# A change to a kernel

A Trainium2 kernel in Tile. Each change is traced through the code before it is run; then its result is given, and at the end why.

## The inputs

From the reference program:

~~~python
D_MODEL = 1024
BATCH = 1
SEQ = 256
DEPTH = 2
GRID_W = 64
CTX_LEN = 256
NORM_EPS = 1e-6
ML_WIDTH = D_MODEL
ML_HEADS = 4
ML_HD = ML_WIDTH // ML_HEADS
ML_CHUNK = 64
ML_M_INIT = -1e30
LRU_WIDTH = D_MODEL
LRU_BLOCKS = 16
LRU_BD = LRU_WIDTH // LRU_BLOCKS
LRU_CONV = 4
LRU_C = 8.0
RW_WIDTH = D_MODEL
RW_HD = 64
RW_HEADS = RW_WIDTH // RW_HD
RW_DECAY_RANK = 64
RW_ICLR_RANK = 64
RW_GATE_RANK = 128
RW_DECAY_SCALE = math.exp(-0.5)
RW_LN_EPS = 64e-5
FFN_HIDDEN = -(-8 * D_MODEL // (3 * 256)) * 256
N_BRANCHES = 3
RW_SPLITS = (RW_WIDTH, RW_WIDTH, RW_WIDTH, 2 * RW_DECAY_RANK, 2 * RW_ICLR_RANK, RW_GATE_RANK)
RW_SEG = 3 * RW_WIDTH + 2 * RW_DECAY_RANK + 2 * RW_ICLR_RANK + RW_GATE_RANK
IN_NAMES = ('ml_q', 'ml_k', 'ml_v', 'ml_o', 'ml_i', 'ml_f', 'lru_x', 'lru_gate', 'rw', 'merge')
IN_SPLITS = (ML_WIDTH, ML_WIDTH, ML_WIDTH, ML_WIDTH, 2 * ML_HEADS, 2 * ML_HEADS, LRU_WIDTH, LRU_WIDTH, RW_SEG, N_BRANCHES * D_MODEL)
IN_WIDTH = sum(IN_SPLITS)
~~~

The reference program's inputs, by name, type and shape:

~~~text
x: float32 [1, 256, 1024]
c: float32 [1, 1024]
ctx: float32 [1, 256, 1024]
c_ctx: float32 [1024]
w_mod: float32 [2, 1024, 6144]
b_mod: float32 [2, 6144]
norm1_w: float32 [2, 1024]
norm2_w: float32 [2, 1024]
w_in: float32 [2, 1024, 12688]
ml_ig_b: float32 [2, 2, 4]
ml_fg_b: float32 [2, 2, 4]
ml_norm_w: float32 [2, 1024]
lru_conv_w: float32 [2, 4, 1024]
lru_conv_b: float32 [2, 1024]
lru_gr_w: float32 [2, 2, 16, 64, 64]
lru_gr_b: float32 [2, 2, 1024]
lru_gi_w: float32 [2, 2, 16, 64, 64]
lru_gi_b: float32 [2, 2, 1024]
lru_lambda: float32 [2, 2, 1024]
rw_mu: float32 [2, 3456]
rw_decay0: float32 [2, 2, 1024]
rw_decay_up: float32 [2, 2, 64, 1024]
rw_iclr0: float32 [2, 2, 1024]
rw_iclr_up: float32 [2, 2, 64, 1024]
rw_gate_up: float32 [2, 128, 1024]
rw_k_k: float32 [2, 1024]
rw_k_a: float32 [2, 1024]
rw_r_k: float32 [2, 1024]
rw_ln_w: float32 [2, 1024]
rw_ln_b: float32 [2, 1024]
out_ml: float32 [2, 1024, 1024]
out_lru: float32 [2, 1024, 1024]
out_rw: float32 [2, 1024, 1024]
w_out: float32 [2, 1024, 1024]
w_ffn_in: float32 [2, 1024, 5632]
w_ffn_out: float32 [2, 2816, 1024]
final_norm_w: float32 [1024]
~~~

## The kernel

This version passes the check below. Parts that the changes do not touch are left out, as marked.

~~~python
import math
from contextlib import ExitStack
import numpy as np
import concourse.bacc as bacc
import concourse.bass as bass
import concourse.tile as tile
from concourse import mybir
from concourse.bass_utils import run_bass_kernel_spmd
F32 = mybir.dt.float32
F32R = mybir.dt.float32r
AF = mybir.ActivationFunctionType
ALU = mybir.AluOpType
# ... lines 13 to 15 left out
L = 2
D = 1024
KC = 8
S = 256
T = 512
# ... lines 21 to 24 left out
MLH = 4
CH = 32
# ... lines 27 to 42 stand in the diff
HK = [2, 4]
MG = [[0, 0], [0, 0]]
# ... lines 45 to 47 left out
WX = 14
ST = 1
# ... lines 50 to 57 stand in the diff
    ("k_k", 8), ("k_a", 8), ("r_k", 8), ("ln_w", 8), ("ln_b", 8), ("ml_norm", 8),
    ("ifb", 2),
# ... lines 60 to 81 left out
NBLK = len(B_IN)
# ... lines 83 to 105 left out
    sm = np.ones((128, S), np.float32)
# ... lines 107 to 123 left out
    vecs = np.zeros((L, 128, NVEC), np.float32)
# ... lines 125 to 127 left out
    wA = np.empty((L, NBLK, 128, 1024), np.float32)
# ... lines 129 to 189 left out
class KB:
    def __init__(self, tc, es, A):
        self.tc, self.nc, self.A, self.es = tc, tc.nc, A, es
        self.sd = "left"
        self.cst = self.pool("cst", 1)
        self.pw = self.pool("pw", 2)
        self.ps = self.pool("ps", 2, space=PSUM)
        self.dr = self.pool("dr", 2, space=DRAM)
        nc = self.nc
        c = self.cst.tile([128, NCST], F32, name="cst")
        nc.scalar.dma_start(out=c, in_=A["cst"])
        self.c = {n: c[:, o:o + k] for n, (o, k) in COFF.items()}
        self.ident = self.c["ident"]
        self.cost, self.cols, self.done = 0.0, 0.0, set()
        self.wx, self.nraw = None, 0
        self.now, self.free, self.locks = 0.0, {"V": 0.0, "S": 0.0}, set()
        self.one = self.cst.tile([128, 1], F32, name="one")
# ... lines 207 to 209 left out
    def pool(self, name, bufs, es=None, **kw):
        return (es or self.es).enter_context(self.tc.tile_pool(name=name, bufs=bufs, **{**({} if "space" in kw else {"reuse_waits": "tile"}), **kw}))
    def psum(self, tag, shape, bufs=None):
        return self.ps.tile(shape, F32, name=tag, tag=tag, bufs=bufs)
    def mm(self, n=T):
        return self.psum("mm", [128, n], 2)
    def sm(self, shape):
        return self.psum("sm", shape, 2)
# ... lines 218 to 224 left out
    def mmul(self, out, lhsT, rhs, start=True, stop=True, quads=False):
        self.nc.tensor.matmul(out, lhsT, rhs, start=start, stop=stop)
        m, n = 1, 1
        for v in lhsT.shape[1:]:
            m *= v
# ... lines 230 to 236 stand in the diff
            c = 10 + 0.5 * n
# ... lines 238 to 244 stand in the diff
        r = ("pe", self.cost + sw, self.cols)
# ... lines 246 to 263 stand in the diff
        with self.tc.manual_schedule(engines={eng.PE, eng.SP, eng.DVE, eng.Activation, eng.Pool}):
            i = None
            while live:
                if i is None:
                    ok = [x for x in live if can(x[2])]
                    ready = [x for x in ok if x[1] <= self.now]
                    if not ready:
                        self.now = min(x[1] for x in ok)
                        continue
# ... lines 273 to 279 stand in the diff
                    if light:
                        i = light[0]
                    elif fill in ready:
                        if sum(c for _, c in recent) < cols + (HYS if burst else -HYS):
                            i = fill
                        burst = i is fill
# ... lines 286 to 292 stand in the diff
                    live.remove(i)
# ... lines 294 to 317 stand in the diff
                    i[2] = v[0]
                i = None
    def split(self, hi, lo, x):
# ... lines 321 to 325 left out
    def rawtile(self):
        self.nraw += 1
        if self.wx is not None and self.nraw % (self.wxn + 2) >= 2:
            return self.wx.tile([128, 1024], F32, name="wx", tag="wx", bufs=self.wxn)
        return self.pw.tile([128, 1024], F32, name="wraw", tag="wraw", bufs=2)
    def more(self, es, n):
# ... lines 332 to 340 stand in the diff
            hi, lo = (self.pw.tile([128, 512], F32R, name=x, tag=x, bufs=3) for x in ("whi", "wlo"))
        else:
            hi, lo = (pool.tile([128, 512], F32R, name=x, bufs=4) for x in ("vhi", "vlo"))
        self.split(hi[:, 0:n], lo[:, 0:n], raw[:, 512 * i:512 * i + n])
        return [x.rearrange("p (k c) -> p k c", c=128) for x in (hi, lo)]
    def wload(self, src, n=1024):
        raw = self.wraw(src, n)
# ... lines 348 to 351 left out
    def gemm(self, ps, w, a, t0=0, n=T, start=True, stop=True, koff=0, nk=KC):
# ... lines 353 to 359 left out
    def gemm2(self, pss, blocks, a, t0=0, hooks=None, pool=None, mid=None, raws=None):
# ... lines 361 to 386 left out
    def products(self, jobs, h):
        raw = [self.wraw(self.A["wA"][j[0]]) for j in jobs[:2]]
        w = {}
        self.stores = []
        def part(n, i, first=False):
            hi, lo = (self.pw.tile([128, 512], F32R, name=x, tag=x, bufs=3) for x in ("whi", "wlo"))
# ... lines 393 to 402 stand in the diff
            if store:
                self.stores.append(store)
# ... lines 405 to 411 stand in the diff
            ps = self.mm()
            for k in range(KC):
                if k % 4 == 0:
                    yield ("until", ("w", w_id, 2 * n + k // 4))
                for i, (x, y) in enumerate(((0, 1), (0, 0), (1, 0))):
# ... lines 417 to 429 stand in the diff
    def params(self, l):
        nc = self.nc
        v = self.cst.tile([128, NVEC], F32, name="vecs", tag="vecs", bufs=1)
        nc.scalar.dma_start(out=v, in_=self.A["vecs"][l])
# ... lines 434 to 441 left out
        self.hka, self.omka, self.hnw = d[:, 86:94], d[:, 94:102], d[:, 102:110]
# ... lines 443 to 454 left out
    def rw_pools(self, es):
        self.re = self.pool("re", 1, es, side=self.sd)
        self.rl = self.pool("rl", 1, es, side=self.sd)
    def shifted(self, ps, j, ns, out):
        nc = self.nc
# ... lines 460 to 469 stand in the diff
        return self.pw.tile([128, T], F32, name="stage", tag="stage", bufs=SB)
    def low_gemm(self, l, h, hooks=None, mid=None, raws=None):
        ps = self.two()
        pss = [ps[:, 0], ps[:, 1]]
        self.gemm2(pss, [(l, BLK[n]) for n in ("dd", "ad")], h, hooks=hooks, mid=mid, raws=raws)
        return pss
    def rw_low(self, l, pss):
        nc = self.nc
        V, SC = nc.vector, nc.scalar
        re, rl = self.re, self.rl
        self.low = {}
        for i, n in enumerate(("dd", "ad")):
            x, xd = (re.tile([128, T], F32, name=t, tag=t) for t in (("kap", "th"), ("bp", "ah"))[i])
# ... lines 483 to 489 stand in the diff
            self.low[n] = []
            for d, (a, b) in enumerate(((x, xd), (xd, x))):
# ... lines 492 to 502 stand in the diff
        def take(ps):
# ... lines 504 to 516 stand in the diff
    def rw_gate(self, l, t0):
        nc = self.nc
        self.gate = self.dr.tile([128, KC, T], F32, name="gate")
        yield ("until", ("gd", l))
# ... lines 521 to 547 stand in the diff
        pd = self.pd[q] = self.dr.tile([128, 3, 2, T], F32, name="pd", bufs=4)
        def job(j, i, n, m, ts):
            def take(ps):
                x = self.stage()
                yield from self.shifted(ps[:, ts:], m, (T - ts) // S, x[:, ts:])
# ... lines 553 to 561 left out
    def rw_prep(self, l, u, ctx_out):
        nc = self.nc
        V, G, SC = nc.vector, nc.gpsimd, nc.scalar
        rl, re = self.rl, self.re
        q, s = u // 2, u % 2
        yo = bool(s or ctx_out)
# ... lines 568 to 570 left out
        yield ("until", ("load", l, u))
        if u > 2:
            yield ("until", ("chain", l, u - 3))
        k, r, v, w = self.loaded.pop(u)
        kap = re.tile([128, 2, S], F32, name="kap")
# ... lines 576 to 592 stand in the diff
            for d in range(2):
                c = slice(256 * m + 128 * d, 256 * m + 128 * d + 128)
                self.mmul(ps[:, d], w[0][:, c], x[d][:, ts], True, False)
                self.mmul(ps[:, d], w[1][:, c], x[d][:, ts], False, True)
            return ps
        def wtanh(j, zw):
            p = 2 * q + j
# ... lines 600 to 664 stand in the diff
                        for hd in range(2):
                            R, o = slice(64 * hd, 64 * hd + 64), 64 * (hd ^ j)
                            self.mmul(pss[j][o:o + 64, c, 0:n], bks[j][R, d, c], kr[R, j, d, c, 0:n], quads=True)
                    yield self.took(0.0)
# ... lines 669 to 675 stand in the diff
                    b = 64 * x + 32 - 32 * j
                    nc.sync.dma_start(out=sc1[x, j].rearrange("q s t -> s q t"), in_=Am[b:b + 32, j, :, :, 0:32].rearrange("p d c t -> p (d c) t"))
# ... lines 678 to 717 stand in the diff
            if not j:
                w = self.rw_aux(l, 2 * q + 1)
            bk = yield from rows(j, x)
            bks.append(bk)
# ... lines 722 to 780 stand in the diff
        self.nc.sync.dma_start(out=x, in_=self.A["aux"][l, p])
        return x
    def rw_load(self, l, ctx_out):
        nc, re = self.nc, self.re
# ... lines 785 to 802 left out
    def rw_solve(self, l, u, Am, sc1):
        nc, G, re = self.nc, self.nc.gpsimd, self.re
        if u:
            yield ("until", ("solve", l, u - 1))
        yield ("wait", DMW)
        N = re.tile([64, 32, 32], F32, name="N")
        nc.sync.dma_start(out=N, in_=sc1.rearrange("x h q s t -> (x h q) s t"))
        yield ("wait", DML)
        et = re.tile([64, 256], F32, name="et")
        for i in range(1, 31):
# ... lines 813 to 821 stand in the diff
        nc.sync.dma_start(out=sc2.rearrange("x h q s t -> (x h q) s t"), in_=N)
        yield ("wait", DML)
        for hd in range(2):
# ... lines 825 to 831 stand in the diff
        V, G, SC = nc.vector, nc.gpsimd, nc.scalar
        rl, re = self.rl, self.re
        yield ("until", ("prep", l, n))
        yield ("until", ("solve", l, n))
        u = self.unit.pop(n)
        yo = bool(n % 2 or ctx_out)
# ... lines 838 to 841 left out
        kr, Am, bkT, PL, UV = (u[x] for x in ("kr", "Am", "bkT", "PL", "UV"))
        Sp = self.state if s else None
        yo = bool(s or ctx_out)
        HJ = [(hd, j) for hd in range(2) for j in range(2)]
        R = [slice(64 * hd, 64 * hd + 64) for hd in range(2)]
        def X(hd, j):
            return R[hd ^ j]
        def U(hd, j):
            b = 64 * (hd ^ j) + 32 - 32 * j
            return slice(b, b + 32)
        def Q(hd, j):
            return slice(64 * hd + 32 * j, 64 * hd + 32 * j + 32)
        Y = rl.tile([128, 8, 64], F32, name="Y", bufs=2) if yo else None
        def tokens(i):
            x = self.psum("xy", [128, 2, 64], 1)
            one = i == 0 and Sp is None
            for d in range(2):
# ... lines 859 to 865 stand in the diff
        for i in range(8):
            last = s == 1 and i == 7
            y = None
            if Sp is not None:
                for d in range(2):
                    for hd, j in HJ:
                        self.mmul(x[U(hd, j), d], kr[R[hd], j, d, i, 0:32], Sp[R[hd], j, d], start=False, stop=d == 1)
# ... lines 873 to 883 stand in the diff
                self.locks.add("sc")
                y = self.psum("sc", [128, 2, 64], 1)
                if Sp is not None:
                    for d in range(2):
# ... lines 888 to 894 stand in the diff
                for hd, j in HJ:
                    self.mmul(us[U(hd, j), j, d], Am[U(hd, j), j, d, i, 0:32], xs[U(hd, j), d])
            yield self.took()
# ... lines 898 to 942 stand in the diff
        V, G, SC = nc.vector, nc.gpsimd, nc.scalar
        re = self.rl
        q, s = u // 2, u % 2
# ... lines 946 to 968 stand in the diff
        for c in range(8):
            for hd in range(2):
                R = slice(64 * hd, 64 * hd + 64)
                self.mmul(yt[R, :, 32 * c:32 * c + 32], Y[:, c], self.ident[:, R])
        yield self.took()
# ... lines 974 to 985 stand in the diff
        nc = self.nc
        c = self.cst.tile([128, KC, 2], F32, name="cT")
        nc.sync.dma_start(out=c, in_=self.A["cT"])
# ... lines 989 to 992 left out
        return self.cst.tile([128, NMOD, 2], F32, name="modv", tag="modv", bufs=2)
# ... lines 994 to 1025 left out
    def norm_sum(self, x, k, t0, t1=T, pool=None, eng=None):
# ... lines 1027 to 1037 left out
    def norm_root(self, t0, t1=T):
        for _ in self.norm_steps(t0, t1):
            pass
    def norm_steps(self, t0, t1=T):
        nc = self.nc
        V, G = nc.vector, nc.gpsimd
# ... lines 1044 to 1052 left out
        G.tensor_tensor(out=r[:, b0:b1], in0=r[:, b0:b1], in1=self.mhalf.broadcast_to([128, b1 - b0]), op=ALU.pow)
# ... lines 1054 to 1057 left out
    def norm(self, x, t0, t1, new, scale, shift, hh, hl, perm=False, ks=range(KC)):
        nc = self.nc
        V, G, SC = nc.vector, nc.gpsimd, nc.scalar
# ... lines 1061 to 1089 left out
    def spill(self, t0, out, func=None, scale=1.0):
        def take(ps):
            x = self.stage()
            if func is not None or scale != 1.0:
# ... lines 1094 to 1100 stand in the diff
        def take(ps):
            x = self.stage()
            self.nc.scalar.activation(out=x[:, t0:], in_=ps[:, t0:], func=func, scale=scale)
# ... lines 1104 to 1109 left out
        V = nc.vector
# ... lines 1111 to 1117 left out
        V.tensor_tensor(out=z, in0=e, in1=den, op=ALU.mult)
        V.tensor_tensor(out=z2, in0=z, in1=z, op=ALU.mult)
# ... lines 1120 to 1123 left out
        V.tensor_tensor(out=acc, in0=acc, in1=z, op=ALU.mult)
        V.tensor_scalar(e, lam, -1.0, 0.0, ALU.mult, ALU.max)
        V.scalar_tensor_tensor(out=acc, in0=acc, scalar=2.0, in1=e, op0=ALU.mult, op1=ALU.add)
# ... lines 1127 to 1130 left out
        V, G, SC = nc.vector, nc.gpsimd, nc.scalar
        l1 = self.l1
        t0 = 0 if ctx_out else S
        a = l1.tile([128, 2, 2, T], F32, name="la")
        th = l1.tile([128, 2, 2, T], F32, name="lth")
# ... lines 1136 to 1177 left out
        SC.activation(out=th.rearrange(f), in_=th.rearrange(f), func=AF.Sqrt)
# ... lines 1179 to 1195 left out
        V, SC = nc.vector, nc.scalar
        i, f, e, lf, Fc, G, on = (self.m2.tile([128, T], F32, name=f"W{x}", bufs=MB)[0:36] for x in ("00", "10", "01", "11", "02", "12", "03"))
# ... lines 1198 to 1202 left out
        SC.activation(out=e, in_=f, func=AF.Abs)
        SC.activation(out=e, in_=e, func=AF.Exp, scale=-1.0)
        SC.activation(out=e, in_=e, func=AF.Ln, bias=1.0)
        V.scalar_tensor_tensor(out=lf, in0=f, scalar=0.0, in1=e, op0=ALU.min, op1=ALU.subtract)
# ... lines 1207 to 1215 left out
        V.tensor_tensor(out=i, in0=i, in1=Fc, op=ALU.subtract)
        scan(G, i, ALU.max, -1e30)
        V.tensor_tensor(out=f, in0=Fc, in1=G, op=ALU.add)
# ... lines 1219 to 1228 left out
        SC.activation(out=self.em, in_=tp[:, 1], func=AF.Exp, scale=-1.0)
    def ml_head(self, l, hd, src, ctx_out, yd):
        nc = self.nc
        V, G, SC = nc.vector, nc.gpsimd, nc.scalar
        m1, m2 = self.m1, self.m2
        t0 = 0 if ctx_out else S
# ... lines 1235 to 1251 left out
        for sb in range(4):
# ... lines 1253 to 1256 left out
            for d in range(2):
                W = m2.tile([128, T], F32, name=f"W{d}{sb}", bufs=MB)
# ... lines 1259 to 1270 left out
        src = [[[0], [0, 1], [0, 1, 2], [0, 1, 2, 3]], [[0, 1], [1], [0, 1, 2, 3], [0, 1, 3]]]
# ... lines 1272 to 1334 left out
        V, SC = nc.vector, nc.scalar
# ... lines 1336 to 1353 left out
        eng = mybir.EngineType
# ... lines 1355 to 1615 left out
_INS = ["xT", "cT", "vecs", "wA", "wB", "wM", "aux", "gup", "lruw", "fnw", "cst"]
# ... lines 1617 to 1619 left out
    A = {n: nc.dram_tensor(f"in_{n}_dram", lay[n].shape, F32, kind="ExternalInput").ap() for n in _INS}
# ... lines 1621 to 1626 left out
~~~

## The check

Each version is built for the chip and then run in the instruction-level simulator with its race detector on. The run must end, and the outputs must be finite and agree with the reference within bounds. A version can fail by a data race, a semaphore race, a deadlock, NaN or inf, wrong values, a read of memory that it has not written, or a refusal by the build. The simulator fills memory that was never written with NaN and refuses most reads of bytes that still belong to an earlier tile. Tile gives a tile its slot at its first write; tiles of one tag take their slots in the order in which the code first writes them, while other ready work may be reordered; a deadlock over slots is found when the kernel is built.

## Change 1, to the kernel above

~~~diff
--- before.py
+++ after.py
@@ -27,16 +27,15 @@
 NCH = T // CH
 DSC = math.exp(-0.5)
 TICK = 3413.0
-DML = 4000
-COLS = [4800, 4800]
+DML = 4500
+COLS = [3000, 3000]
 GDP = 1
 ORD = [0, 0]
 SL = 1000
-SW = 60
-THR = 3100
-PW = 2500
+SW = 230
+PW = 1700
 HYS = 0
-DMW = 4000
+DMW = 5500
 DMR = 5000
 JW = 4
 JD = 6
@@ -50,8 +49,9 @@
 NR = [0, 1, 3]
 NB = 2
 MB = 1
-LAT = 110
-WAIT = [0, 0, 0]
+LAT = 60
+PED = 350
+SWL = 60
 VEC = [
     ("norm1_w", 8), ("norm2_w", 8), ("b_mod", 48), ("conv_w", 32), ("conv_b", 8),
     ("gr_b", 16), ("gi_b", 16), ("lam", 16), ("mu", 27), ("decay0", 16), ("iclr0", 16),
@@ -230,7 +230,7 @@
         for v in rhs.shape[1:]:
             n *= v
         if rhs.dtype == F32R:
-            c = 0.42 * n + 3 if n >= 256 else 213
+            c = 0.45 * n + 2 if n >= 256 else 232
         elif m <= 32:
             c = 12 + 0.4 * n
         elif quads:
@@ -238,7 +238,7 @@
         elif m <= 64:
             c = 26 + 0.9 * n
         else:
-            c = 1.72 * n if n > 2 else 30
+            c = 1.72 * n if n > 2 else 205
         self.cost += c
         self.cols += n * lhsT.shape[0] / 128
     def took(self, sw=SW):
@@ -246,18 +246,19 @@
         self.cost = self.cols = 0.0
         return r
     def op(self, e, cost, after=0.0):
-        self.free[e] = max(self.free[e], self.now + LAT, after) + cost
+        self.free[e] = max(self.free[e], self.since - (LAT if e == self.by else 0), after) + cost
         return self.free[e]
     def at(self, e, cost):
-        return ("on", self.op(e, cost) - SL)
+        t = self.op(e, cost)
+        return ("on", t - SL, t + LAT, e)
     def end(self, e, cost):
         return ("at", self.op(e, cost) + LAT)
     def weave(self, tasks, cols):
-        live = [[g, 0.0, None, False] for g in tasks]
+        live = [[g, 0.0, None, False, 0.0, None] for g in tasks]
         fill = live[-1]
         self.now, recent = 0.0, []
         self.free = {"V": 0.0, "S": 0.0, "G": 0.0}
-        tick, slow, count, burst = TICK, 1.0, 0.0, False
+        tick, count, burst = TICK, 0.0, False
         def can(c):
             return c is None or (c[1] not in self.locks if c[0] == "lock" else c in self.done)
         eng = mybir.EngineType
@@ -273,7 +274,7 @@
                     i = ready[0]
                     while self.now > tick:
                         tick += TICK
-                        slow, count = (1.0 if count > THR else 2.0), 0.0
+                        count = 0.0
                     while recent and recent[0][0] < self.now - TICK:
                         recent.pop(0)
                     light = [x for x in ready if x[3]]
@@ -286,7 +287,11 @@
                     i[3] = False
                     if i[2] and i[2][0] == "lock":
                         self.locks.add(i[2][1])
+                        i[4] = self.now
+                    elif i[2]:
+                        i[4] = max(i[4], self.now)
                     i[2] = None
+                self.since, self.by, i[5] = i[4], i[5], None
                 try:
                     k, *v = next(i[0])
                 except StopIteration:
@@ -294,24 +299,26 @@
                     i = None
                     continue
                 if k == "pe":
-                    self.now += v[0] * slow
+                    self.now += v[0]
                     count += v[1]
                     recent.append((self.now, v[1]))
+                    i[4] = self.now + PED
                     if i is fill:
                         i = None
                     continue
                 if k == "spawn":
-                    live.insert(live.index(i) + 1, [v[0], 0.0, None, False])
+                    live.insert(live.index(i) + 1, [v[0], 0.0, None, False, max(self.now, self.since), None])
                     continue
                 if k == "aside":
-                    live.insert(0, [v[0], 0.0, None, True])
+                    live.insert(0, [v[0], 0.0, None, True, v[1], None])
                     continue
                 if k == "wait":
-                    i[1] = self.now + v[0]
+                    i[1] = i[4] = max(self.now, self.since) + v[0]
                 elif k == "at":
-                    i[1] = v[0]
+                    i[1] = i[4] = v[0]
                 elif k == "on":
                     i[1], i[3] = v[0], True
+                    i[4], i[5] = v[1:] if len(v) > 1 else (v[0], None)
                 elif k == "lock":
                     i[2] = (k, v[0])
                 else:
@@ -332,9 +339,9 @@
         self.wx, self.wxn = self.pool("wx", n, es, side=self.sd), n
         self.nraw = -1
         es.callback(lambda: setattr(self, "wx", None))
-    def wraw(self, src, n=1024):
+    def wraw(self, src, n=1024, eng=None):
         raw = self.rawtile()
-        self.nc.sync.dma_start(out=raw[:, 0:n], in_=src)
+        (eng or self.nc.sync).dma_start(out=raw[:, 0:n], in_=src)
         return raw
     def wpart(self, raw, i, n=512, pool=None):
         if pool is None:
@@ -393,10 +400,10 @@
             x = raw[n][:, 512 * i:512 * i + 512]
             self.nc.scalar.copy(hi, x)
             if not first:
-                yield self.at("S", 520)
+                yield self.at("S", 615)
             self.nc.vector.tensor_tensor(out=lo, in0=x, in1=hi.bitcast(F32), op=ALU.subtract)
             w[2 * n + i] = [x.rearrange("p (k c) -> p k c", c=128) for x in (hi, lo)]
-            yield self.end("V", 602)
+            yield self.end("V", 760)
             self.done.add(("w", w_id, 2 * n + i))
         def evac(n, ps):
             store = yield from jobs[n][2](ps)
@@ -405,7 +412,7 @@
             self.done.add(("evac", w_id, n))
         w_id = len(self.done)
         for i in range(2):
-            yield ("aside", part(0, i, True))
+            yield ("aside", part(0, i, True), 0.0)
         for n, (_, t0, take) in enumerate(jobs):
             if n > 1:
                 yield ("until", ("evac", w_id, n - 2))
@@ -417,13 +424,13 @@
                     self.mmul(ps[:, t0:], w[2 * n + k // 4][x][:, k % 4], h[y][:, k, t0:], start=k == 0 and i == 0, stop=k == KC - 1 and i == 2)
                     yield self.took(0.0)
                 if k % 4 == 0 and n + 1 < len(jobs):
-                    yield ("aside", part(n + 1, k // 4))
+                    yield ("aside", part(n + 1, k // 4), 0.0)
                     if k == 4 and n + 2 < len(jobs):
-                        raw.append(self.wraw(self.A["wA"][jobs[n + 2][0]]))
+                        raw.append(self.wraw(self.A["wA"][jobs[n + 2][0]], eng=self.nc.scalar))
                 if k == 3:
                     while self.stores:
                         self.stores.pop(0)()
-            yield ("aside", evac(n, ps))
+            yield ("aside", evac(n, ps), self.now + PED)
         yield ("until", ("evac", w_id, len(jobs) - 1))
         while self.stores:
             self.stores.pop(0)()
@@ -460,10 +467,10 @@
         p3 = ps.rearrange("p (s t) -> p s t", s=ns)
         o3 = out.rearrange("p (s t) -> p s t", s=ns)
         nc.scalar.activation(out=o3, in_=p3, func=AF.Identity, scale=self.omm[:, j:j + 1])
-        yield self.at("S", 571)
+        yield self.at("S", 686)
         for a, b in ((slice(1, S), slice(0, S - 1)), (slice(0, S - 1), slice(1, S))):
             nc.vector.scalar_tensor_tensor(out=o3[:, :, a], in0=p3[:, :, b], scalar=self.hmu[:, j:j + 1], in1=o3[:, :, a], op0=ALU.mult, op1=ALU.add)
-            yield self.at("V", 660)
+            yield self.at("V", 748)
     def tmp(self, shape, tag="tmp", bufs=1):
         return self.re.tile(shape, F32, name=tag, tag=tag, bufs=bufs)
     def stage(self, n=T):
@@ -483,7 +490,7 @@
             yield from self.shifted(pss[i], 24 + i, 2, x)
             if n == "dd":
                 SC.activation(out=x, in_=x, func=AF.Tanh)
-                yield self.at("S", 520)
+                yield self.at("S", 632)
             for d in range(2):
                 nc.sync.dma_start(out=xd[64 - 64 * d:128 - 64 * d], in_=x[64 * d:64 * d + 64])
             yield ("wait", DMS)
@@ -492,11 +499,11 @@
                 hi = re.tile([128, T], F32R, name="lowhi", tag="al")
                 st = rl.tile([128, T], F32R, name=f"{n}{d}")
                 SC.copy(st[0:64], a[0:64])
-                yield self.at("S", 520)
+                yield self.at("S", 619)
                 SC.copy(hi[64:128], b[64:128])
-                yield self.at("S", 520)
+                yield self.at("S", 617)
                 V.tensor_tensor(out=st[64:128], in0=b[64:128], in1=hi[64:128].bitcast(F32), op=ALU.subtract)
-                yield self.at("V", 602)
+                yield self.at("V", 689)
                 self.low[n].append(st)
         self.done.add(("low", l))
     def rw_gd(self, l, t0):
@@ -504,13 +511,12 @@
             x = self.stage()
             yield from self.shifted(ps[:, t0:], 26, (T - t0) // S, x[:, t0:])
             self.nc.scalar.activation(out=x[:, t0:], in_=x[:, t0:], func=AF.Tanh, scale=0.5)
-            yield self.at("S", 520)
+            yield self.at("S", 632)
             self.nc.vector.tensor_scalar(x[:, t0:], x[:, t0:], 0.5, 0.5, ALU.mult, ALU.add)
-            yield self.at("V", 335)
-            self.gd = self.rl.tile([128, 2, T], F32R, name="gd", tag="UV", bufs=2)
+            yield self.at("V", 421)
+            self.gd = self.rl.tile([128, 2, T], F32R, name="gd", tag="UV0", bufs=2)
             self.split(self.gd[:, 0, t0:], self.gd[:, 1, t0:], x[:, t0:])
-            self.op("S", 520)
-            yield self.end("V", 602)
+            yield ("at", self.op("V", 693, self.op("S", 620) + LAT) + LAT)
             self.done.add(("gd", l))
             return None
         return ((l, BLK["gd"]), t0, take)
@@ -521,27 +527,27 @@
         raw = self.rl.tile([128, 1024], F32, name="gup", tag="bkT", bufs=2)
         nc.sync.dma_start(out=raw, in_=self.A["gup"][l])
         yield ("wait", 4500)
-        w = self.rl.tile([128, 2, KC, 128], F32R, name="gw", tag="UV", bufs=2)
+        w = [self.rl.tile([128, KC, 128], F32R, name="gw", tag=x, bufs=2) for x in ("UV0", "UV1")]
         for i in range(2):
-            hi, lo = (w[:, x, 4 * i:4 * i + 4].rearrange("p k c -> p (k c)") for x in range(2))
+            hi, lo = (x[:, 4 * i:4 * i + 4].rearrange("p k c -> p (k c)") for x in w)
             x = raw[:, 512 * i:512 * i + 512]
             nc.scalar.copy(hi, x)
-            yield self.at("S", 520)
+            yield self.at("S", 618)
             nc.vector.tensor_tensor(out=lo, in0=x, in1=hi.bitcast(F32), op=ALU.subtract)
-            yield self.end("V", 602)
+            yield self.end("V", 689)
         store = None
         for p in range(KC):
             gp = self.psum(("sc", "xy")[p % 2], [128, T], 1)
             for i, (v, g) in enumerate(((0, 1), (0, 0), (1, 0))):
-                self.mmul(gp[:, t0:], w[:, v, p], self.gd[:, g, t0:], start=i == 0, stop=i == 2)
-            yield self.took()
+                self.mmul(gp[:, t0:], w[v][:, p], self.gd[:, g, t0:], start=i == 0, stop=i == 2)
+            yield self.took(SWL)
             if store:
                 store()
                 yield ("wait", GWT)
             y = self.rl.tile([128, T], F32, name="gy", tag="Y", bufs=2)
             nc.scalar.copy(y[:, t0:], gp[:, t0:])
             store = lambda p=p, y=y: nc.sync.dma_start(out=self.gate[:, p, t0:], in_=y[:, t0:])
-            yield self.at("S", 478)
+            yield self.at("S", 587)
         store()
         self.done.add(("gate", l))
     def rw_proj(self, l, q, ctx_out):
@@ -576,17 +582,15 @@
         kr = rl.tile([128, 2, 2, 8, 64], F32, name="kr", bufs=3)
         Am = rl.tile([128, 2, 2, 8, 64], F32, name="Am", bufs=3)
         PL = rl.tile([128, 2, 2, 8, 1], F32, name="PL", bufs=3)
-        bv = None
-        if yo:
-            bp = re.tile([128, 2, S], F32, name="bp")
+        bp = None
         def ct(x):
             return x.rearrange("p (c t) -> p c t", t=CH)
         def axsplit(x):
             ah, al = (re.tile([128, 512], F32R, name=n) for n in ("ah", "al"))
             SC.copy(ah, x)
-            yield self.at("S", 520)
+            yield self.at("S", 612)
             V.tensor_tensor(out=al, in0=x, in1=ah.bitcast(F32), op=ALU.subtract)
-            yield self.end("V", 602)
+            yield self.end("V", 791)
             return ah, al
         def low(w, x, m):
             ps = self.sm([128, 2, S])
@@ -600,65 +604,67 @@
             th = re.tile([128, 2, S], F32, name="th")
             for d in range(2):
                 SC.activation(out=th[:, d], in_=zw[:, d], func=AF.Tanh, scale=0.5, bias=self.hdec[:, 8 * d + p:8 * d + p + 1])
-                yield self.at("S", 358)
+                yield self.at("S", 470)
             return th
         def decay(j, th, za):
             p = 2 * q + j
             at = re.tile([128, 2, S], F32, name="at")
             for d in range(2):
                 SC.activation(out=at[:, d], in_=za[:, d], func=AF.Tanh, scale=0.5, bias=self.hicl[:, 8 * d + p:8 * d + p + 1])
-                yield self.at("S", 358)
-            V.tensor_scalar(th, th, 1.0, None, ALU.add)
-            yield self.at("V", 335)
+                yield self.at("S", 474)
+            self.locks.discard("sm")
+            SC.activation(out=th, in_=th, func=AF.Identity, bias=self.one)
+            yield self.at("S", 633)
             V.tensor_tensor_scan(th[:, 0], self.c["scanm"], th[:, 0], 0.0, ALU.mult, ALU.add)
-            yield self.at("V", 335)
+            yield self.at("V", 811)
             V.tensor_tensor_scan(th[:, 1, ::-1], self.c["scanm"], th[:, 1, ::-1], 0.0, ALU.mult, ALU.add)
-            yield self.at("V", 335)
+            yield self.at("V", 910)
             pp = re.tile([128, 2, 8, 33], F32, name="pp")
             V.memset(pp[:, 0, :, 0:1], 1.0)
             V.memset(pp[:, 1, :, 32:33], 1.0)
             for d in range(2):
                 SC.activation(out=pp[:, d, :, 1 - d:33 - d], in_=ct(th[:, d]), func=AF.Exp, scale=-0.5 * DSC)
-                yield self.at("S", 307)
+                yield self.at("S", 418)
             SC.activation(out=th, in_=th, func=AF.Exp, scale=0.5 * DSC)
-            self.op("S", 520)
+            self.op("S", 633)
             kt = re.tile([128, 2, S], F32, name="kt")
-            V.tensor_scalar(kt, at, self.hka[:, p:p + 1], self.omka[:, p:p + 1], ALU.mult, ALU.add)
-            yield self.at("V", 456)
+            SC.activation(out=kt, in_=at, func=AF.Identity, scale=self.hka[:, p:p + 1], bias=self.omka[:, p:p + 1])
+            yield self.at("S", 633)
             V.tensor_tensor(out=kt, in0=kt, in1=k[:, j:j + 1].broadcast_to([128, 2, S]), op=ALU.mult)
-            yield self.at("V", 602)
+            yield self.at("V", 776)
             V.tensor_copy(PL[:, j, 0], pp[:, 0, :, 32:33])
             V.tensor_copy(PL[:, j, 1, ::-1], pp[:, 1, :, 0:1])
-            yield self.at("V", 150)
+            yield self.at("V", 373)
             return th, at, pp, kt
         def rows(j, x):
             p = 2 * q + j
             ko, bo = 32 * j, 32 - 32 * j
             cs, at, pp, kt = x
             V.scalar_tensor_tensor(out=at, in0=at, scalar=1.0, in1=kap[:, j:j + 1].broadcast_to([128, 2, S]), op0=ALU.add, op1=ALU.mult)
-            yield self.at("V", 602)
+            yield self.at("V", 756)
             bk = re.tile([128, 2, 8, 64], F32, name="bk", bufs=2)
             for d in range(2):
                 f = (lambda x: x[:, ::-1, ::-1]) if d else (lambda x: x)
                 V.tensor_tensor(out=f(bk[:, d, :, ko:ko + 32]), in0=ct(kt[:, d]), in1=ct(cs[:, d]), op=ALU.mult)
-                yield self.at("V", 335)
+                yield self.at("V", 507)
                 V.scalar_tensor_tensor(out=f(bk[:, d, :, bo:bo + 32]), in0=ct(at[:, d]), scalar=0.5, in1=ct(cs[:, d]), op0=ALU.mult, op1=ALU.mult)
-                yield self.at("V", 335)
+                yield self.at("V", 508)
                 V.tensor_tensor(out=f(kr[:, j, d, :, 0:32]), in0=ct(kap[:, j]), in1=pp[:, d, :, d:32 + d], op=ALU.mult)
-                yield self.at("V", 335)
+                yield self.at("V", 510)
                 if yo:
                     o = kr[:, j, d, :, 32:64]
                     V.tensor_tensor(out=o[:, ::-1] if d else o, in0=ct(r[:, j]), in1=pp[:, d, :, 1 - d:33 - d], op=ALU.mult)
-                    yield self.at("V", 335)
+                    yield self.at("V", 493)
             if yo:
                 V.tensor_tensor(out=bp[:, j], in0=kt[:, 0], in1=kt[:, 1], op=ALU.add)
-                yield self.at("V", 335)
+                yield self.at("V", 500)
                 V.scalar_tensor_tensor(out=bp[:, j], in0=r[:, j], scalar=self.vec("r_k", p), in1=bp[:, j], op0=ALU.mult, op1=ALU.mult)
-                yield self.at("V", 396)
+                yield self.at("V", 509)
             yield ("at", self.free["V"] + LAT)
             return bk
         def chunks(bks):
             for d in range(2):
+                yield ("lock", "sm")
                 pss = [self.sm([128, 8, 64]) for _ in range(2)]
                 for c in range(8):
                     for j in range(2):
@@ -669,7 +675,8 @@
                 mk = self.c["masks"][:, 64 * d:64 * d + n]
                 for j in range(2):
                     V.tensor_tensor(out=Am[:, j, d, :, 0:n], in0=pss[j][:, :, 0:n], in1=mk[:, None, :].broadcast_to([128, 8, n]), op=ALU.mult)
-                    self.op("V", 68 + 8 * n / 0.96)
+                    self.op("V", 155 + 8.3 * n)
+                self.locks.discard("sm")
                 yield ("at", self.free["V"] + LAT)
             for j in range(2):
                 for x in range(2):
@@ -678,40 +685,51 @@
         sq = self.tmp([128, 2, S])
         for j in range(2):
             SC.activation(out=sq[:, j], in_=k[:, j], func=AF.Square, scale=self.vec("k_k", 2 * q + j))
-            yield self.end("S", 358)
+            yield self.end("S", 501)
         w = yield from axsplit(w)
+        yield ("lock", "sm")
         ss = self.sm([128, 4, 2])
         for b in range(4):
             self.mmul(ss[:, b], sq[:, b // 2, 128 * (b % 2):128 * (b % 2) + 128], self.c["bones"])
         yield self.took()
         rn = re.tile([128, 8], F32, name="rn")
         V.tensor_scalar(rn, ss.rearrange("p a b -> p (a b)"), 1e-24, None, ALU.max)
-        t = self.op("V", 80)
+        t = self.op("V", 164)
         G.tensor_tensor(out=rn, in0=rn, in1=self.mhalf.broadcast_to([128, 8]), op=ALU.pow)
         t = self.op("G", PW, t + LAT)
         zw = low(w, self.low["dd"], 0)
-        yield self.took()
+        yield self.took(SWL)
         th = yield from wtanh(0, zw)
+        self.locks.discard("sm")
         yield ("on", t)
         rb = self.tmp([128, 8, 64])
         V.tensor_copy(rb, rn[:, :, None].broadcast_to([128, 8, 64]))
-        yield self.end("V", 335)
+        yield self.end("V", 614)
+        yield ("lock", "sm")
         nps = self.sm([128, 2, S])
         for b in range(4):
             nc.tensor.transpose(nps[:, b // 2, 128 * (b % 2):128 * (b % 2) + 128], rb[:, 2 * b:2 * b + 2].rearrange("p a b -> p (a b)"), self.ident)
         yield ("pe", 440, 512)
         for j in range(2):
             V.scalar_tensor_tensor(out=kap[:, j], in0=k[:, j], scalar=self.vec("k_k", 2 * q + j), in1=nps[:, j], op0=ALU.mult, op1=ALU.mult)
-            yield (self.end if j else self.at)("V", 396)
+            yield (self.end if j else self.at)("V", 476)
+        self.locks.discard("sm")
         sc1 = self.dr.tile([2, 2, 16, 32, 32], F32, name="sc1")
         bks = []
         for j in range(2):
             if j:
                 w = yield from axsplit(w)
+                yield ("lock", "sm")
                 zw = low(w, self.low["dd"], 0)
-                yield self.took()
+                yield self.took(SWL)
+            else:
+                if u:
+                    yield ("until", ("prep", l, u - 1))
+                if yo:
+                    bp = re.tile([128, 2, S], F32, name="bp")
+                yield ("lock", "sm")
             za = low(w, self.low["ad"], 1)
-            yield self.took()
+            yield self.took(SWL)
             if j:
                 th = yield from wtanh(1, zw)
             x = yield from decay(j, th, za)
@@ -722,59 +740,74 @@
             if j:
                 self.done.add(("rows", l, u))
         yield from chunks(bks)
+        yield ("spawn", self.rw_solve(l, u, Am, sc1))
+        yield ("spawn", self.rw_tok(l, u, ctx_out, bks, bp, v, dict(kr=kr, Am=Am, PL=PL)))
+    def rw_tok(self, l, u, ctx_out, bks, bp, v, unit):
+        nc = self.nc
+        V, G, SC = nc.vector, nc.gpsimd, nc.scalar
+        rl = self.rl
+        yo = bool(u % 2 or ctx_out)
+        PL = unit["PL"]
+        HJ = [(hd, j) for hd in range(2) for j in range(2)]
+        R = [slice(64 * hd, 64 * hd + 64) for hd in range(2)]
         for j in range(2):
             G.tensor_tensor(out=bks[j], in0=bks[j], in1=PL[:, j].broadcast_to([128, 2, 8, 64]), op=ALU.mult)
-            t = self.op("G", 1855)
-        yield ("spawn", self.rw_solve(l, u, Am, sc1))
+            t = self.op("G", 1904, self.free["V"])
+        vr = self.tmp([128, 8, 2, 32], "kt")
+        SC.copy(vr[:, ::-1, :, ::-1].rearrange("p c j t -> p j c t"), v.rearrange("p j (c t) -> p j c t", t=CH))
+        self.op("S", 615)
         if u == 0:
             yield ("until", ("gate", l))
         if u > 1:
             yield ("until", ("chain", l, u - 2))
-        yield ("at", t + LAT)
-        bkT = rl.tile([128, 2, 2, 8, 64], F32, name="bkT", bufs=2)
-        def quads(e, out, ps, rows=slice(0, 64)):
-            for hd in range(2):
-                for p in range(2):
-                    x = ps[64 * p + rows.start:64 * p + rows.stop, :, 64 * hd:64 * hd + 64]
-                    (SC.copy if e == "S" else V.tensor_copy)(out(hd, p), x)
-                    yield self.at(e, 334 if e == "V" else 264)
-        def tokens(x):
-            ps = self.sm([128, 4, 128])
-            for m in range(4):
-                nc.tensor.transpose(ps[:, m], x[:, 128 * m:128 * m + 128], self.ident)
-            return ps
-        for j in range(2):
-            for d in range(2):
-                ps = tokens(bks[j][:, d].rearrange("p c t -> p (c t)"))
-                yield ("pe", 440, 512)
-                yield from quads("SV"[d], lambda hd, p: bkT[64 * (hd ^ j):64 * (hd ^ j) + 64, j, d, p::2], ps)
+        UV = [rl.tile([128, 2, 8, 64], F32, name=f"UV{j}", bufs=2) for j in range(2)]
+        for d in range(2):
+            yield ("lock", "sm")
+            ps = self.sm([128, 8, 64])
+            for c in range(8):
+                for hd, j in HJ:
+                    b = 64 * (hd ^ j) + 32 * j
+                    x = vr[R[hd], c, j] if d else v[R[hd], j, CH * c:CH * c + CH]
+                    self.mmul(ps[b:b + 32, c], x, self.ident[R[hd], R[hd]])
+            yield self.took()
+            for j in range(2):
+                SC.copy(UV[j][:, d], ps)
+                t1 = self.at("S", 582)
+                if j:
+                    self.locks.discard("sm")
+                yield t1
+        bv = None
         if yo:
             if u > 1 and (ctx_out or u > 3):
                 yield ("until", ("tail", l, u - 2 if ctx_out else u - 4))
             bv = rl.tile([128, 2, S], F32, name="bv", bufs=2)
+            yield ("lock", "sm")
             bps = self.sm([128, 2, S])
             for hd in range(2):
-                self.mmul(bps[64 * hd:64 * hd + 64], self.c["bones"][:, hd:hd + 1].broadcast_to([128, 64]), bp)
+                self.mmul(bps[R[hd]], self.c["bones"][:, hd:hd + 1].broadcast_to([128, 64]), bp)
             self.cost /= 2
             yield self.took()
             V.tensor_tensor(out=bv, in0=bps, in1=v, op=ALU.mult)
-            yield self.at("V", 602)
-        UV = rl.tile([128, 2, 2, 8, 64], F32, name="UV", bufs=2)
-        vs = []
+            self.locks.discard("sm")
+            yield self.at("V", 691)
+        yield ("at", t + LAT)
+        bkT = rl.tile([128, 2, 2, 8, 64], F32, name="bkT", bufs=2)
         for d in range(2):
-            x = self.tmp([128, 8, 2, 32], "kt" if d else "tmp")
-            SC.copy((x[:, ::-1, :, ::-1] if d else x).rearrange("p c j t -> p j c t"), v.rearrange("p j (c t) -> p j c t", t=CH))
-            vs.append(x)
-            yield self.end("S", 520)
-        for d in range(2):
-            ps = tokens(vs[d].rearrange("p c j t -> p (c j t)"))
-            yield ("pe", 440, 512)
+            yield ("lock", "sm")
+            pss = [self.sm([128, 8, 64]) for _ in range(2)]
+            for c in range(8):
+                for j in range(2):
+                    for hd in range(2):
+                        o = 64 * (hd ^ j)
+                        self.mmul(pss[j][o:o + 64, c], bks[j][R[hd], d, c], self.ident[R[hd], R[hd]], quads=True)
+            yield self.took()
             for j in range(2):
-                def rows(hd, p):
-                    b = 64 * (hd ^ j) + 32 * j
-                    return UV[b:b + 32, j, d, p::2]
-                yield from quads("SV"[d], rows, ps, slice(32 * j, 32 * j + 32))
-        self.unit[u] = dict(kr=kr, Am=Am, bkT=bkT, PL=PL, UV=UV, bv=bv)
+                SC.copy(bkT[:, j, d], pss[j])
+                t1 = self.at("S", 582)
+                if j:
+                    self.locks.discard("sm")
+                yield t1
+        self.unit[u] = dict(unit, bkT=bkT, UV=UV, bv=bv)
         self.done.add(("prep", l, u))
     def rw_aux(self, l, p):
         x = self.re.tile([128, 512], F32, name="ax", bufs=2)
@@ -813,9 +846,9 @@
             w = 31 - i
             tv = et[:, 0:i * w].rearrange("p (a b) -> p a b", b=w)
             G.tensor_tensor(out=tv, in0=N[:, 0:i, i:i + 1].broadcast_to([64, i, w]), in1=N[:, i:i + 1, i + 1:32].broadcast_to([64, i, w]), op=ALU.mult)
-            yield ("on", self.op("G", 130 + 1.74 * i * w) - 1500)
+            yield ("on", self.op("G", 280 + 2.3 * i * w) - 1500)
             G.tensor_tensor(out=N[:, 0:i, i + 1:32], in0=N[:, 0:i, i + 1:32], in1=tv, op=ALU.subtract)
-            yield ("on", self.op("G", 149 + 2.1 * i * w) - 1500)
+            yield ("on", self.op("G", 340 + 2.1 * i * w) - 1500)
         G.memset(N.rearrange("p s t -> p (s t)")[:, 0:1024:33], -1.0)
         yield ("on", self.op("G", 100) + LAT)
         sc2 = self.dr.tile([2, 2, 16, 32, 32], F32, name="sc2")
@@ -825,7 +858,7 @@
             for j in range(2):
                 b = 64 * hd + 32 - 32 * j
                 nc.sync.dma_start(out=Am[b:b + 32, j, :, :, 0:32].rearrange("p d c t -> p (d c) t"), in_=sc2[hd, j].rearrange("q s t -> s q t"))
-        self.ready[u] = self.now + DMR
+        self.ready[u] = max(self.now, self.since) + DMR
         self.done.add(("solve", l, u))
     def rw_chain(self, l, n, ctx_out, emit):
         nc = self.nc
@@ -859,7 +892,7 @@
                 for hd, j in HJ:
                     b = 64 * (hd ^ j) + 32 * j
                     v = slice(b, b + 32)
-                    self.mmul(x[U(hd, j), d], Am[v, j, d, i, 0:32], UV[v, j, d, i], start=d == 0 or one, stop=one)
+                    self.mmul(x[U(hd, j), d], Am[v, j, d, i, 0:32], UV[j][v, d, i], start=d == 0 or one, stop=one)
             return x
         x = tokens(0)
         yield self.took()
@@ -873,11 +906,11 @@
                 yield self.took()
             xs = rl.tile([128, 2, 64], F32, name="xs", bufs=2)
             V.tensor_copy(xs, x)
-            t = self.op("V", 198)
+            t = self.op("V", 288)
             if not last and Sp is not None:
                 sd = rl.tile([128, 2, 2, 64], F32, name="sd")
                 V.tensor_tensor(out=sd, in0=Sp, in1=PL[:, :, :, i].broadcast_to([128, 2, 2, 64]), op=ALU.mult)
-                self.op("V", 335)
+                self.op("V", 527)
             if yo:
                 if "sc" in self.locks:
                     yield ("lock", "sc")
@@ -888,7 +921,7 @@
                         for hd, j in HJ:
                             self.mmul(y[Q(hd, j), d], kr[R[hd], j, d, i, 32:64], Sp[R[hd], j, d], start=d == 0, stop=False)
                     yield self.took(0.0)
-            yield ("at", t + LAT + WAIT[0])
+            yield ("at", t + LAT)
             u2 = self.two()
             us, sp = (u2[:, :, 128 * a:128 * a + 128].rearrange("p j (d v) -> p j d v", v=64) for a in range(2))
             for d in range(2):
@@ -898,45 +931,47 @@
             for hd, j in HJ:
                 b = U(hd, j)
                 if j:
-                    SC.copy(UV[b, j, :, i], us[b, j])
-                    self.op("S", 158)
+                    SC.copy(UV[j][b, :, i], us[b, j])
+                    self.op("S", 256)
                 else:
-                    V.tensor_copy(UV[b, j, :, i], us[b, j])
-                    self.op("V", 198)
+                    V.tensor_copy(UV[j][b, :, i], us[b, j])
+                    self.op("V", 290)
             if i < 7:
                 x = tokens(i + 1)
                 yield self.took(0.0)
-            yield ("at", max(self.free[e] for e in "VS") + LAT + WAIT[1])
+            yield ("at", max(self.free[e] for e in "VS") + LAT)
             Sn = None
             if not last:
                 for d in range(2):
                     for j in range(2):
                         for hd in range(2):
-                            self.mmul(sp[R[hd], j, d], bkT[X(hd, j), j, d, i], UV[X(hd, j), j, d, i], quads=True)
+                            self.mmul(sp[R[hd], j, d], bkT[X(hd, j), j, d, i], UV[j][X(hd, j), d, i], quads=True)
                 yield self.took()
                 Sn = rl.tile([128, 2, 2, 64], F32, name="Sn", bufs=2)
                 if Sp is None:
                     V.tensor_copy(Sn, sp)
                 else:
                     V.tensor_tensor(out=Sn, in0=sp, in1=sd, op=ALU.add)
-            snt = self.op("V", 335) + LAT + WAIT[2]
+            snt = self.op("V", 424) + LAT
             if yo:
                 for d in range(2):
                     for hd, j in HJ:
-                        self.mmul(y[Q(hd, j), d], Am[X(hd, j), j, d, i, 32:64], UV[X(hd, j), j, d, i], start=Sp is None, stop=Sp is None or d == 1)
+                        self.mmul(y[Q(hd, j), d], Am[X(hd, j), j, d, i, 32:64], UV[j][X(hd, j), d, i], start=Sp is None, stop=Sp is None or d == 1)
                 yield self.took()
                 o = Y[:, i:8 - i:7 - 2 * i] if i < 4 else (Y[:, i:6 - i:7 - 2 * i] if i < 7 else Y[:, ::-7])
                 if i < 4:
                     V.tensor_copy(o, y)
                 else:
                     V.tensor_tensor(out=o, in0=y, in1=o, op=ALU.add)
-                self.op("V", 198)
+                self.op("V", 282)
                 self.locks.discard("sc")
             yield ("at", snt)
             Sp = Sn
         self.state = Sp
         self.done.add(("chain", l, n))
         if yo:
+            if n > (0 if ctx_out else 1):
+                yield ("until", ("tail", l, n - 1 if ctx_out else n - 2))
             yield ("spawn", self.rw_tail(l, n, Y, u["bv"], emit))
     def rw_tail(self, l, u, Y, bv, emit):
         nc = self.nc
@@ -946,23 +981,23 @@
         m = re.tile([128, 8], F32, name="m")
         V.tensor_reduce(m, Y, AX.X, ALU.add)
         V.tensor_scalar(m, m, -1.0 / 64, None, ALU.mult)
-        yield self.at("V", 670)
+        yield self.at("V", 950)
         V.tensor_tensor(out=Y, in0=Y, in1=m[:, :, None].broadcast_to([128, 8, 64]), op=ALU.add)
-        yield self.at("V", 602)
+        yield self.at("V", 770)
         sq = re.tile([128, 8, 64], F32, name="ysq", tag="ysq")
         SC.activation(out=sq, in_=Y, func=AF.Square)
-        yield self.at("S", 520)
+        yield self.at("S", 633)
         vr = re.tile([128, 8], F32, name="var")
         V.tensor_reduce(vr, sq, AX.X, ALU.add)
         V.tensor_scalar(vr, vr, 1.0 / 64, 64e-5, ALU.mult, ALU.add)
-        yield self.at("V", 670)
+        yield self.at("V", 851)
         G.tensor_tensor(out=vr, in0=vr, in1=self.mhalf.broadcast_to([128, 8]), op=ALU.pow)
-        yield ("on", self.op("G", 1500))
+        yield ("on", self.op("G", 1738))
         V.tensor_tensor(out=Y, in0=Y, in1=vr[:, :, None].broadcast_to([128, 8, 64]), op=ALU.mult)
         ts = slice(S * s, S * s + S)
         gt = re.tile([128, 2, S], F32, name="gt", tag="ysq")
         nc.sync.dma_start(out=gt, in_=self.gate[:, 2 * q:2 * q + 2, ts])
-        yield self.at("V", 680)
+        yield self.at("V", 910)
         yield ("wait", 2500)
         yield ("lock", "sc")
         yt = self.psum("sc", [128, 2, S], 1)
@@ -974,12 +1009,12 @@
         for j in range(2):
             p = 2 * q + j
             V.scalar_tensor_tensor(out=bv[:, j], in0=yt[:, j], scalar=self.vec("ln_w", p), in1=bv[:, j], op0=ALU.mult, op1=ALU.add)
-            yield self.at("V", 396)
+            yield self.at("V", 474)
         self.locks.discard("sc")
         for j in range(2):
             p = 2 * q + j
             V.scalar_tensor_tensor(out=gt[:, j], in0=bv[:, j], scalar=self.vec("ln_b", p), in1=gt[:, j], op0=ALU.add, op1=ALU.mult)
-            yield self.at("V", 396)
+            yield self.at("V", 511)
         emit(q, s, gt)
         self.done.add(("tail", l, u))
     def cond(self, es):
@@ -1094,7 +1129,7 @@
                 self.nc.scalar.activation(out=x[:, t0:], in_=ps[:, t0:], func=func or AF.Copy, scale=scale)
             else:
                 self.nc.scalar.copy(x[:, t0:], ps[:, t0:])
-            yield self.at("S", 478)
+            yield self.at("S", 587)
             return lambda: self.nc.sync.dma_start(out=out[:, t0:], in_=x[:, t0:])
         return take
     def spill_now(self, t0, out, func=None, scale=1.0):
~~~

### Trace

1. Hunks in order.
 - Constants change; `THR` and `WAIT` go, `PED` and `SWL` arrive.
 - `op`, `at` and `weave` get new task fields `i[4]`, `i[5]` and `self.since`, `self.by`.
 - `wraw` gains `eng`; `products` prefetches on the scalar queue.
 - `gd` and `gw` move from tag `UV` to `UV0`/`UV1`.
 - `bp` moves; `decay` uses ScalarE for two affine steps.
 - A lock `"sm"` guards the PSUM tag `sm` (2 slots).
 - `rw_tok` becomes a spawned task with matmul transposes and split `UV[j]`.
 - The chain indexes `UV[j]` and waits for an earlier tail.

2. Do the weave fields line up? `at` yields `("on", t - SL, t + LAT, e)`, so `v` has three items and `v[1:]` has two, filling `i[4], i[5]`. A plain `("on", x)` takes `(v[0], None)`. Live entries have six fields in all three constructors. `"aside"` now needs `v[1]`; the three printed yields supply it. Other yields may stand in omitted lines.

3. Is `self.since` set before `op` reads it? `weave` sets it just before `next(i[0])`. The printed constructor does not set it. `norm_root` drives `norm_steps` outside `weave`, and its yields are partly left out. The constructor's `free` has no "G" key, so a G-costed `op` before the first weave would already fail. Printed `op` calls all sit in woven generators. A small doubt remains about omitted lines.

4. Can the scalar-queue prefetch wait on something behind it? At `k == 4` of job n, `until ("w", w_id, 2n+1)` has passed. Both `part(n, ...)` copies and subtractions are therefore already emitted. Raw n+2 reuses storage whose readers precede it, so the DMA's wait on VectorE has no later ScalarE dependency.

5. Tags `UV0`/`UV1`. `gd` is 2*512*4 = 4096 bytes and each `gw` is 8*128*4 = 4096. Each tag has two slots, giving 16384 bytes in all, equal to the former two slots of 8192. The order in `UV0` is gd, gw, unit 0, unit 1. Unit 0 takes a slot left by gd or gw, whose last readers are the gate matmuls; `yield ("until", ("gate", l))` precedes the first write. Unit 2 needs unit 0's chain, and `("chain", l, u - 2)` supplies it.

6. Two tasks now share `sm`: prep u+1 and tok u. Could a third tile be written before an older one has its reader emitted? First hold: `ss` and `zw`, read by `rn` and `wtanh`, then discard. Second: `nps`, read by two kap operations, then discard. j=0: `za`, with discard in `decay` after both `at` activations. j=1: `zw` and `za`, same discard. Each `chunks` trip holds two tiles and discards after both mask multiplies. In tok, one UV tile is read twice, `bps` once, and the bkT pair once each; every discard follows the last read. Omitted users of `sm` cannot be judged.

7. Does any task hold `sm` while waiting on another task? Prep waits for `("prep", l, u - 1)` before `yield ("lock", "sm")`. Tok waits for gate, chain and tail outside every hold. The chain's new tail wait comes after `locks.discard("sc")`, and the tail needs only `sc`. For ctx_out, chain 1 waits on tail 0, already spawned. Without it, chain 3 waits on tail 1; chain 2 waits on tail 0 only if its `yo` is true, which is false for even n. No cycle appears.

8. Shared single-slot tiles while tok u overlaps prep u+1. Tok reads `bks`, `bp`, `vr` (tag `kt`) and `v`. The next `kt`, `bk` and `bp` are created only after the wait for prep u. Before it, prep u+1 writes ah/al, tmp, rn, th and kap; none is read by tok, whose old `tmp` use is gone. Kt of j=1 had its last readers in `rows`, before `vr` is written. The next `v` load is in omitted lines, but `v` was read after `("rows", l, u)` before too, and rows u+1 still implies prep u.

9. Units u+1 and u-1 share the `sc1` tag. Could the sc1 write for u+1 be emitted before the N load of u-1 on the sync queue? Chunks u+1 needs prep u, hence chain u-2, hence solve u-2. Solve u-1 then loads N about DMW = 5500 later, while chain u-2 still has its own DMR and eight steps, followed by the rest of prep. The load comes first by a wide modelled margin. For u-1 = 0, all of prep 1 lies between.

10. Are the UV values right? hd=0,j=0 gives b=0; hd=0,j=1: 96; hd=1,j=0: 64; hd=1,j=1: 32. All four quadrants are written, each by one row half. Out[t, v] is the sum over channels of `v[k, t]*ident`, or v[v, t]. For d=1, `vr` has c and t reversed, as before. Chunk 0, 3 and 7 differ only in `c`. Copying the whole `ps` leaves the other j's values in UV[0] quadrants 32 and 96. The chain overwrites exactly those, U(hd,0)=32 and 96, at chunk i before `UV[j][X(hd, j), d, i]` is read. UV[1] is likewise overwritten at 0 and 64.

11. Do the row halves collide in PSUM? hd=0 and hd=1 write different quadrants of one bank. The Trainium skill's PSUM page reports measured row-tile errors for one bank and quadrant; its quoted guide is stricter about whole banks. Here, as in `chunks`, quadrants stay disjoint. Every matmul has start=True and nothing accumulates, so bit clearing does no harm.

12. bkT: `pss[j][o:o+64, c]` receives tok by channel from `bks[j][R[hd], d, c]`, with o = 64*(hd^j), matching the old placement. Both halves are filled, 8*64*4 = 2048 bytes, one bank. The in-place G multiply by PL is emitted earlier, and Tile orders it before the matmuls. `bk` is wholly written at ko and bo, so zeros in the identity meet no NaN.

13. Operand legality in `decay`: Identity of th plus `self.one` is th + 1, and kt = hka*at + omka. The ScalarE page allows per-partition scale and bias. The write of `self.one` is not in the printed lines.

14. `Y` has two slots. With ctx_out, chain n starts after chain n-1, which now ends after tail n-2, so the reused slot's readers are emitted; without it, `Y` exists only for odd n, and chain n-2 ends after tail n-4. `bv` keeps its u-2 or u-4 tail wait.

15. Weighing: no printed line leads to a fault. The riskiest access is the sharing of `sm` and `kt` by prep u+1 and tok u, closed by the lock and by `yield ("until", ("prep", l, u - 1))`. What remains is omitted lines and a timing-dependent slot deadlock. The forecast is that the version will pass.

Verdict before the run: it passes the check (chance of passing: 80 in 100).

### Result

The version passed the check. It also gave the right result on a Trainium2 chip.

## Why change 1 passed

A near version deadlocked:

~~~text
DeadlockException: Deadlock detected!
Tile vecs_17690 (needed by I-17691, InstDMACopy from kernel.py::446) is waiting for a slot of tag 'vecs' (without tag= or offset=, a tile's tag is its name) of pool 'cst' (bufs=1); all of that tag's slots are held by vecs_212.
Tile ysq_10898 (needed by I-10899, InstActivation from kernel.py::992) is waiting for a slot of tag 'ysq' (without tag= or offset=, a tile's tag is its name) of pool 'rl' (bufs=1); all of that tag's slots are held by gt_10388.
[cut]
~~~

From that version to this one (the hunks that bear on the fault; 5 others are left out):

~~~diff
--- before.py
+++ after.py
@@ -28,14 +28,13 @@
 DSC = math.exp(-0.5)
 TICK = 3413.0
-DML = 4000
-COLS = [4800, 4800]
+DML = 4500
+COLS = [3000, 3000]
 GDP = 1
 ORD = [0, 0]
 SL = 1000
 SW = 230
-THR = 3100
 PW = 1700
 HYS = 0
-DMW = 4000
+DMW = 5500
 DMR = 5000
 JW = 4
@@ -853,7 +847,7 @@
             tv = et[:, 0:i * w].rearrange("p (a b) -> p a b", b=w)
             G.tensor_tensor(out=tv, in0=N[:, 0:i, i:i + 1].broadcast_to([64, i, w]), in1=N[:, i:i + 1, i + 1:32].broadcast_to([64, i, w]), op=ALU.mult)
-            yield ("on", self.op("G", 240 + 2.0 * i * w) - 1500)
+            yield ("on", self.op("G", 280 + 2.3 * i * w) - 1500)
             G.tensor_tensor(out=N[:, 0:i, i + 1:32], in0=N[:, 0:i, i + 1:32], in1=tv, op=ALU.subtract)
-            yield ("on", self.op("G", 300 + 1.85 * i * w) - 1500)
+            yield ("on", self.op("G", 340 + 2.1 * i * w) - 1500)
         G.memset(N.rearrange("p s t -> p (s t)")[:, 0:1024:33], -1.0)
         yield ("on", self.op("G", 100) + LAT)
@@ -977,4 +971,6 @@
         self.done.add(("chain", l, n))
         if yo:
+            if n > (0 if ctx_out else 1):
+                yield ("until", ("tail", l, n - 1 if ctx_out else n - 2))
             yield ("spawn", self.rw_tail(l, n, Y, u["bv"], emit))
     def rw_tail(self, l, u, Y, bv, emit):
~~~

The fragile place is tag `ysq` of pool `rl`, bufs=1. Each `rw_tail` first writes `sq` there, then `gt`. The last printed compute reader of `gt` is the `scalar_tensor_tensor` after `self.locks.discard("sc")`; `emit` then takes it. Between its load and that reader, the tail yields at a 2500 wait and the `sc` lock. If a second tail emits its `sq` activation there, the activation waits for `gt`, while the work that frees `gt` comes later in the emitted order, likely behind it on an engine queue.

The near run shows this: `ysq_10898`, needed by an `InstActivation`, waits while `gt_10388` holds the slot. The message cuts off the rest of the cycle. The `vecs` line is likely the next layer's load, waiting for readers stuck behind it.

This version waits on `("tail", l, n - 1 if ctx_out else n - 2)` before it spawns. With `ctx_out`, chain 1 waits on tail 0; without it, chain 3 waits on tail 1. Only one tail of a layer is live, so `gt` has its readers before the next `sq`. The rule comes from the message and from the stated slot order. The kernel before the change has the same `ysq` pair without this wait; likely its modelled times kept tails apart. The near diff also moves constants and Pool costs; the wait alone was not run.

The trace in hindsight. The forecast was right. The decision rested on steps 6 to 8, the `sm` lock and the `("prep", l, u - 1)` wait, which hold but are not what the near run tested. Step 7 read the new tail wait only for a cycle and step 14 only for `Y`. Neither followed `ysq`, the single slot that `sq` and `gt` share, so the main risk stayed unclosed; step 15 left it as a general "timing-dependent slot deadlock". The pass settles the doubts of steps 3 and 13 on `self.since` and `self.one`. Step 14 needs chains to run one after another, a call in left-out lines; step 9 rested on a modelled margin.

To carry over. When a change retimes interleaved generators, list every bufs=1 tag that one generator writes twice, such as `ysq`, and find the wait that keeps a second instance from writing it before the first instance's last reader is emitted.
